# A change to a kernel

A Trainium2 kernel in raw Bass. Each change is traced through the code before it is run; then its result is given, and at the end why.

## The inputs

From the reference program:

~~~python
D_MODEL = 1024
BATCH = 1
SEQ = 256
DEPTH = 2
CHUNK = 64
N_MIXERS = 2
N_HEADS = 16
HEAD_DIM = D_MODEL // N_HEADS
IDX_HEADS = 8
IDX_DIM = 64
TOPK_MAX = 256
Q_BLOCK = 128
ATTN_SPLITS = (D_MODEL, 2 * D_MODEL, 3 * D_MODEL,
               3 * D_MODEL + IDX_HEADS * IDX_DIM,
               3 * D_MODEL + IDX_HEADS * IDX_DIM + IDX_DIM)
ATTN_PROJ = 3 * D_MODEL + IDX_HEADS * IDX_DIM + IDX_DIM + IDX_HEADS
SSM_WIDTH = D_MODEL
SSM_GROUP = 16
SSM_GROUPS = SSM_WIDTH // SSM_GROUP
SSM_STATE = 64
SSM_GROUP_BLOCK = 16
D_FF = 2816
CONV_WIDTH = 3
EPS = 1e-6
kernel_name = 'hybrid_dsa_s5_convffn_adaln'
_drawn_inputs = setup_inputs
def setup_inputs(seed: int = 0) -> dict:
    key = jax.random.key(seed)
    ks = jax.random.split(key, 24)
    f32 = jnp.float32
    n_attn = (DEPTH + 1) // 2
    n_ssm = DEPTH // 2
    G, P, GS = SSM_GROUPS, SSM_STATE, SSM_GROUP
    def nrm(k, shape, std):
        return std * jax.random.normal(k, shape, f32)
    lam_im_base = math.pi * jnp.arange(P, dtype=f32)
    return {
        'x': nrm(ks[0], (BATCH, SEQ, D_MODEL), 1.0),
        'c': nrm(ks[1], (BATCH, D_MODEL), 1.0),
        'mod_w': nrm(ks[2], (DEPTH, D_MODEL, 6 * D_MODEL), 0.5 * D_MODEL ** -0.5),
        'mod_b': nrm(ks[3], (DEPTH, 6 * D_MODEL), 0.02),
        'norm_mix_g': 1.0 + nrm(ks[4], (DEPTH, D_MODEL), 0.02),
        'norm_ffn_g': 1.0 + nrm(ks[5], (DEPTH, D_MODEL), 0.02),
        'attn_w_in': nrm(ks[6], (n_attn, D_MODEL, ATTN_PROJ), D_MODEL ** -0.5),
        'attn_w_out': nrm(ks[7], (n_attn, D_MODEL, D_MODEL), D_MODEL ** -0.5),
        'ssm_w_in': nrm(ks[8], (n_ssm, D_MODEL, SSM_WIDTH), D_MODEL ** -0.5),
        'ssm_lam_re': -0.5 + nrm(ks[9], (n_ssm, G, P), 0.01),
        'ssm_lam_im': lam_im_base + nrm(ks[10], (n_ssm, G, P), 0.01),
        'ssm_log_dt': jax.random.uniform(ks[11], (n_ssm, G), f32,
                                         minval=math.log(1e-3), maxval=math.log(1e-1)),
        'ssm_b_re': nrm(ks[12], (n_ssm, G, P, GS), (2.0 * GS) ** -0.5),
        'ssm_b_im': nrm(ks[13], (n_ssm, G, P, GS), (2.0 * GS) ** -0.5),
        'ssm_c_re': nrm(ks[14], (n_ssm, G, GS, P), 0.5),
        'ssm_c_im': nrm(ks[15], (n_ssm, G, GS, P), 0.5),
        'ssm_d': nrm(ks[16], (n_ssm, G, GS), 1.0),
        'ssm_w_glu': nrm(ks[17], (n_ssm, SSM_WIDTH, 2 * D_MODEL), SSM_WIDTH ** -0.5),
        'ffn_w_up': nrm(ks[18], (DEPTH, D_MODEL, 2 * D_FF), D_MODEL ** -0.5),
        'ffn_conv_w': nrm(ks[19], (DEPTH, CONV_WIDTH, 2 * D_FF), CONV_WIDTH ** -0.5),
        'ffn_conv_b': nrm(ks[20], (DEPTH, 2 * D_FF), 0.02),
        'ffn_w_down': nrm(ks[21], (DEPTH, D_FF, D_MODEL), D_FF ** -0.5),
        'final_g': 1.0 + nrm(ks[22], (D_MODEL,), 0.02),
    }
def setup_inputs(seed=0):
    import zlib
    import numpy as np
    out = dict(_drawn_inputs(seed))
    spreads = {}
    factors = {'norm_mix_g': 2.717,
     'norm_ffn_g': 6.643,
     'ssm_lam_re': 200.0,
     'ffn_conv_b': 7.192,
     'final_g': 24.568,
     'ssm_lam_im': 64.0,
     'ssm_log_dt': 64.0,
     'ssm_b_re': 64.0,
     'ssm_b_im': 64.0,
     'ssm_c_re': 64.0,
     'ssm_c_im': 64.0}
    for name, (base, spread) in spreads.items():
        noise = np.random.default_rng([zlib.crc32(name.encode()), seed]).standard_normal(out[name].shape)
        drawn = base * np.exp(spread * noise) if base else spread * noise
        out[name] = __import__('jax').numpy.asarray(drawn.astype(out[name].dtype))
    for name, factor in factors.items():
        out[name] = (out[name] * factor).astype(out[name].dtype)
    return out
~~~

## The kernel

This version passes the check below. Parts that the changes do not touch are left out, as marked.

~~~python
from contextlib import ExitStack
import numpy as np
import concourse.bass as bass
from concourse import mybir
from concourse.bass import ds
F32 = mybir.dt.float32
F32R = mybir.dt.float32r
ALU = mybir.AluOpType
ACT = mybir.ActivationFunctionType
AX = mybir.AxisListType
P = 128
D = 1024
KT = D // P
T = 256
HEADS, HD = 16, 64
# ... lines 16 to 21 left out
RAW, SPL = 6, 3
N_IN = 30
N_OUT = KT
# ... lines 25 to 28 left out
W_OUT = W_IN + N_IN
W_FFN0 = W_OUT + N_OUT
W_SIN = W_FFN0 + N_FFN
W_GLU = W_SIN + N_SIN
W_FFN1 = W_GLU + N_GLU
N_SLOTS = W_FFN1 + N_FFN
S_KI, S_WI, S_QI, S_Q, S_K, S_V = 0, 1, 2, 6, 14, 22
# ... lines 36 to 41 stand in the diff
TWO_PI = 6.283185307179586
ROUND = 12582912.0
C1, C2 = 6.28125, 0.0019350051879882812
# ... lines 45 to 51 left out
def build(nc, t):
    with ExitStack() as ctx:
        def sb(name, shape, dt=F32):
            return ctx.enter_context(nc.sbuf_tensor(name, shape, dt))
        def sem(name):
            return ctx.enter_context(nc.semaphore(name))
# ... lines 58 to 63 left out
        mraw = sb("mraw", [P, MS, 1024])
        gm = sb("gm", [P, 512])
        tmp8 = sb("tmp8", [P, KT * T])
# ... lines 67 to 77 left out
        modc = sb("modc", [P, 2 * 48])
        modb = sb("modb", [P, 2 * 48])
# ... lines 80 to 86 left out
        slope = sb("slope", [P, HEADS])
        epsc = sb("epsc", [P, 1])
        sides = sb("sides", [P, 2])
# ... lines 90 to 95 stand in the diff
            return a
        cur = [0]
        qkv = carve(cur, N_IN * T).rearrange("p (n t) -> p n t", n=N_IN)
# ... lines 99 to 130 left out
        kbd = mraw[:].rearrange("p a (m l n) -> p (a m) l n", m=2, l=LCH)
# ... lines 132 to 134 left out
        va = tmp8[:, 0:512].rearrange("p (q r j) -> p q r j", q=4, r=2)
        vb = tmp8[:, 512:1024].rearrange("p (q r j) -> p q r j", q=4, r=2)
        ust = tmp8[:, 1024:1536].rearrange("p (a q j) -> p a q j", a=2, q=4)
        g2_f = tmp8[:, 1536:2048]
# ... lines 139 to 144 left out
        mslot = ([mraw[:, s, :] for s in range(MS)],
                 [tmp8[:, 0:1024], tmp8[:, 1024:2048], ffn[:, 0:1024], ffn[:, 1024:2048]])
        early = arena[:, 0:3 * MS * 1024].rearrange("p (s n) -> p s n", n=1024)
# ... lines 148 to 167 left out
        m_early = [sem(f"m_early{j}") for j in range(3 * MS)]
# ... lines 169 to 171 left out
        m_loaded = [sem(f"m_loaded{j}") for j in range(MS)]
        m_late = [sem(f"m_late{j}") for j in range(3)]
        m_odd = [sem(f"m_odd{j}") for j in range(MS)]
        hi_ready, lo_ready, slot_used = sem("hi_ready"), sem("lo_ready"), sem("slot_used")
        first_hi, first_lo, first_used = sem("first_hi"), sem("first_lo"), sem("first_used")
        ones_in = sem("ones_in")
# ... lines 178 to 183 stand in the diff
        set_up = sem("set_up")
        cond_ready = sem("cond_ready")
        prm_v, prm_a = sem("prm_v"), sem("prm_a")
# ... lines 187 to 189 left out
        act_hi, act_lo = sem("act_hi"), sem("act_lo")
# ... lines 191 to 220 left out
        def _(sp_):
            def load_w(n, i=0, free=True):
                if free:
                    sp_.wait_ge(lo_ready, n + RAW * i - RAW + 1)
                sp_.dma_start(raw[:, n % RAW, :], t["w"][n + RAW * i, :, :]).then_inc(w_loaded[n % RAW], 16)
# ... lines 226 to 232 stand in the diff
            def load_half(n, h):
                sp_.dma_start(raw_half[:, n, h, :], t["w"][n, :, 512 * h:512 * h + 512]).then_inc(
                    (w_first, w_loaded)[h][n], 16)
            def load_early(c):
                for s in range((c - 1) * MS, c * MS):
                    sp_.dma_start(early[:, s, :], t["mw"][MS + s, :, :]).then_inc(m_early[s], 16)
            for k in range(0, KT, 2):
                sp_.dma_start(x[:, k:k + 2, :], t["x"][:, k:k + 2, :]).then_inc(x_in, 16)
            load_m(0)
# ... lines 242 to 248 left out
            for dst, name in ((conv[:], "conv"), (dcol[:], "dcol"), (slope[:], "slope"), (ndist, "ndist"), (sides[:], "sides")):
                sp_.dma_start(dst, t[name]).then_inc(small_in, 16)
            load_m(4)
            with sp_.Fori(0, 4) as i:
                for n in range(RAW, 2 * RAW):
                    load_w(n, i)
            for n in range(W_OUT, W_OUT + RAW):
                load_w(n)
            def load_att(c, i=0):
                for s in range(MS):
                    sp_.wait_ge(mod_used, (c - 2 + 2 * i) * MS + s + 1)
                    sp_.dma_start(mslot[c % 2][s], t["mw"][(c + 2 * i) * MS + s, :, :]).then_inc((m_loaded, m_odd)[c % 2][s], 16)
            with sp_.Fori(0, 3) as i:
                load_att(C_ATT + 2, i)
                load_att(C_ATT + 3, i)
            load_att(C_OUT)
            for n in range(W_OUT + RAW, W_OUT + KT):
                load_w(n)
            sp_.wait_ge(pv_done, PAIRS)
            for s in range(MS):
# ... lines 269 to 282 stand in the diff
            for c in range(2):
                for s in range(MS):
                    load_w(W_GLU + RAW + 3 + MS * c + s)
                    sp_.dma_start(last[:, MS * c + s, :], t["mw"][(C_GLU + c) * MS + s, :, :]).then_inc(m_late[1 + c], 16)
            first = W_GLU + RAW + 3 + 2 * MS
            loops = (N_SLOTS - first) // RAW
            with sp_.Fori(0, loops) as i:
                for n in range(first, first + RAW):
                    load_w(n, i)
            for n in range(first + RAW * loops, N_SLOTS):
                load_w(n)
            for m in range(KT):
                sp_.wait_ge(fin_ready, m + 1)
                sp_.dma_start(t["out"][:, m, :], tmp[:, m, :]).then_inc(out_done, 16)
            sp_.wait_ge(out_done, 16 * KT)
        @block.tensor
        def _(pe):
# ... lines 300 to 304 left out
            def project(out, n, i=0, phase=None):
                pe.wait_ge(lo_ready, n + RAW * i + 1)
                for k in range(KT):
                    if phase is not None:
                        pe.wait_ge(act_lo, KT * phase + k + 1)
                    mm = three(out, n, k * P, hh[:, k, :], hl[:, k, :], k == 0, k == KT - 1)
                mm.then_inc(slot_used, 1)
# ... lines 312 to 318 stand in the diff
                        src = late[:, s, :]
                        pe.wait_ge(m_late[0], 16 * MS)
                    elif c >= C_GLU:
# ... lines 322 to 328 stand in the diff
                        src = early[:, (c - 1) * MS + s, :]
                        pe.wait_ge(m_early[(c - 1) * MS + s], 16)
                    elif not odd:
                        pe.wait_ge(m_loaded[s], 16 * (c // 2 + i))
                    else:
                        src = mslot[1][s]
                        pe.wait_ge(m_odd[s], 16 * ((c - 3) // 2 + i))
                    for kk in range(2):
                        k = 2 * s + kk
                        j = k % 4
                        mm = pe.matmul(gv[32 * j:32 * j + 2, :], cond[:, k, 1 - odd:3 - odd],
                                       src[:, kk * 512:kk * 512 + 512], start=(k < 4 and not odd),
# ... lines 341 to 347 stand in the diff
                    if pair < 2:
                        mm = pe.matmul(misc[:, 2 * q:2 * q + 2], gm[:, q * P:(q + 1) * P], picks[:], start=True, stop=True)
                    else:
                        mm = pe.transpose(misc[:, q * P:(q + 1) * P], gm[:, q * P:(q + 1) * P], ident[:])
                mm.then_inc(cols_done, 1)
            def open_bank(bank):
                pe.matmul(bank, zrow[:, 0:P], zrow[:], start=True, stop=True, skip_group_check=True)
            def part(out, n, tiles, phase):
                pe.wait_ge(lo_ready, n + 1)
                for k in tiles:
                    pe.wait_ge(act_lo, KT * phase + k + 1)
# ... lines 359 to 361 left out
            def project_two(outs, n, phase, opened=False, tiles=range(KT)):
                pe.wait_ge(lo_ready, n + 2)
                for k in tiles:
                    pe.wait_ge(act_lo, KT * phase + k + 1)
# ... lines 366 to 372 left out
                open_bank(acc[:, 0, :])
            def open_rest():
                for b in range(1, 4):
# ... lines 376 to 382 stand in the diff
                        filler()
                    pe.wait_ge(sq_ready, KT * n + k + 1)
                    mm = pe.matmul(misc[32 * (k % 4):32 * (k % 4) + 1, T:2 * T], ones[:, 0:1], tmp[:, k, :],
# ... lines 386 to 403 left out
            def half(n, h):
                pe.wait_ge((first_lo, lo_ready)[h], n + 1)
                for kk in range(4):
                    k = 4 * h + kk
                    pe.wait_ge(act_lo, k + 1)
# ... lines 409 to 415 left out
            norm(0, 0, None)
            pe.wait_ge(cond_ready, 1)
            gemv(0)
            spread_root(0, misc[:, T:2 * T])
            gemv(1)
            columns(0)
            half(0, 0)
            pe.wait_ge(gm_ready, 1)
            gemv(2)
# ... lines 425 to 447 left out
            pe.wait_ge(mod_col, C_PROJ // 2)
# ... lines 449 to 468 left out
            def scores(p, a):
                pe.wait_ge(stage_ready, 6 if isinstance(p, int) and p < 2 else 3 * (p + 1))
# ... lines 471 to 481 left out
            def turn(p, a):
                pe.wait_ge(p_ready, 4 * (p + 1))
                pe.wait_ge(act_lo, KT + p)
# ... lines 485 to 488 left out
            def values(p, a):
                pe.wait_ge(tr_out, p + 1)
                pe.wait_ge(v_ready, p + 1)
                for e in range(2):
                    rows = slice(HD * e, HD * e + HD)
# ... lines 494 to 520 left out
            for p in range(5, PAIRS):
                if p + 2 < PAIRS:
                    scores(p + 2, p % 2)
                if p == PAIRS - 1:
                    pe.wait_ge(v_ready, p)
                    part(acc[:, 0, 0:T], W_OUT, range(6), 1)
                turn(p, p % 2)
                if p == PAIRS - 1:
                    part(acc[:, 1, 0:T], W_OUT + 1, range(4), 1)
# ... lines 530 to 532 left out
                if p + 2 < PAIRS:
                    gemv(C_ATT + p + 2)
            part(acc[:, 1, 0:T], W_OUT + 1, range(4, 6), 1)
# ... lines 536 to 540 left out
            norm(1, C_OUT // 2, misc[:, T:2 * T], open_rest, open_first, lambda: gemv(C_OUT))
            gemv(C_OUT + 1)
            def ffn_phase(layer, base, phase):
# ... lines 544 to 555 left out
                project_two((up[:, 0, 0:T], up[:, 0, T:2 * T]), base, phase, opened=True)
                up_step(1, base + 2)
                def two_steps(i, pair=None):
                    for h in range(2):
                        n = base + 4 + 3 * h
                        pe.wait_ge(conv_s, 4 * (FT * layer + 2 * i + h + 1))
                        up_step(h, n, i)
                        down_step(h, n + 2, i, 2 * i + h)
# ... lines 564 to 579 stand in the diff
                        two_steps(i)
                down_step(0, base + 64, 0, 20)
                down_step(1, base + 65, 0, 21, last=True)
            ffn_phase(0, W_FFN0, 2)
            def lag_kernels(mts):
                for mt in mts:
                    for q in range(4):
                        pair = mt * 4 + q
                        for r in range(2):
                            mm = pe.matmul(up[32 * q:32 * q + 32, mt // 4, (mt % 4) * P:(mt % 4 + 1) * P],
                                           bpow[:, r, pair, LCH - 1, :], cpow[:, :, r, pair * 32:pair * 32 + 32],
# ... lines 591 to 593 left out
            lag_kernels(range(0, 5))
            norm(2, C_SIN // 2, misc[:, T:2 * T], lambda: lag_kernels(range(5, KT - 1)))
            gemv(C_SIN)
# ... lines 597 to 603 stand in the diff
                for r, bank in ((0, gv), (1, misc)):
                    for q in range(4):
                        mm = pe.transpose(bank[:, q * P:(q + 1) * P], bpow_r[:, r, (4 * mt + q) * P:(4 * mt + q + 1) * P],
# ... lines 607 to 636 left out
            def emit(mt):
# ... lines 638 to 641 left out
                for l in range(LCH):
                    for r in range(2):
                        for q in range(4):
                            pair = mt * 4 + q
                            mm = pe.matmul(y[32 * q:32 * q + 32, :, l], cpow[:, (l + 1) % 4, r, pair * 32:pair * 32 + 32],
# ... lines 647 to 669 left out
            for m in range(KT):
                for g in range(2):
                    if m >= 2:
                        pe.wait_ge(glu_s, m - 1)
                    if m == 0 and g == 0:
                        project_two((acc[:, 0, 0:T], acc[:, 1, 0:T]), W_GLU, 4, tiles=range(KT - 3, KT - 2))
                        part(acc[:, 2, 0:T], W_GLU + 2, range(KT - 2), 4)
                        project_two((acc[:, 0, 0:T], acc[:, 1, 0:T]), W_GLU, 4, tiles=range(KT - 2, KT))
                    elif m == 1 and g == 0:
                        part(acc[:, 2, 0:T], W_GLU + 2, range(KT - 2, KT), 4)
                        pe.wait_ge(bt_dve, KT)
                        columns(C_SIN // 2)
# ... lines 682 to 684 left out
            norm(3, C_GLU // 2, misc[:, T:2 * T], open_rest, open_first, lambda: gemv(C_GLU))
            gemv(C_GLU + 1)
            ffn_phase(1, W_FFN1, 5)
            norm(4, CH, misc[:, T:2 * T])
        @block.scalar
        def _(act):
            def split_hi(n, i=0, ring=True):
                act.wait_ge(w_loaded[n % RAW], 16 * (n // RAW + 1 + i))
                if ring:
# ... lines 694 to 702 stand in the diff
                    act.dma_start(mslot[c % 2][s], t["mw"][(c + i) * MS + s, :, :]).then_inc((m_loaded, m_odd)[c % 2][s], 16)
            def square(norm, k):
                if norm == 0:
                    if k % 2 == 0:
                        act.wait_ge(x_in, 64)
                else:
                    act.wait_ge(x_upd, KT * (norm - 1) + k + 1)
                act.activation(tmp[:, k, :], x[:, k, :], ACT.Square).then_inc(sq_ready, 1)
# ... lines 711 to 717 stand in the diff
            def fetch_root():
                act.activation(idle[:], epsc[:], ACT.Sqrt)
            def norm_hi(norm, phase, sh, row=None):
                for k in range(KT):
                    if k == KT - 2 and row is not None:
                        row_out(row)
                    act.wait_ge(hp_ready, KT * norm + k + 1)
                    act.activation(hh[:, k, :], tmp[:, k, :], ACT.Identity, bias=modc[:, sh + k:sh + k + 1]).then_inc(act_hi, 1)
# ... lines 726 to 729 left out
            act.activation(cond[:, :, 1], craw[:], ACT.Silu).then_inc(cond_ready, 1)
# ... lines 731 to 746 left out
            def first_in(k):
                act.wait_ge(hp_ready, k + 1)
                sh = 4 + k if k < 4 else 8 + k
                act.activation(hh[:, k, :], tmp[:, k, :], ACT.Identity, bias=modc[:, sh:sh + 1]).then_inc(act_hi, 1)
            act.wait_ge(csum, 1)
            row_out(0)
            first_half(0, 0)
            first_half(1, 0)
            act.wait_ge(mod_col, 1)
# ... lines 756 to 762 left out
            act.wait_ge(mod_col, 2)
# ... lines 764 to 767 left out
            for n in range(RAW):
# ... lines 769 to 773 left out
                if n == 3:
                    act.wait_ge(act_lo, KT)
                    load_m(C_PROJ + 1)
                    act.wait_ge(mod_used, MS * (C_PROJ + 1))
                    load_m(C_PROJ + 2)
            def tile_out(n, i=0):
                act.wait_ge(slot_used, n + RAW * i + 1)
                act.activation(qkv_f[:, ds((n + RAW * i) * T, T)], up[:, n % 2, 0:T], ACT.Copy).then_inc(qkv_ready, 1)
# ... lines 782 to 803 left out
            def exps(p, a):
                act.wait_ge(mx_ready, 2 * (p + 1))
                for e in range(2):
                    act.activation(sp[:, a, e, 0:T], sp[:, a, e, 0:T], ACT.Exp, bias=nmx[:, a, e:e + 1],
                                   accum_out=rs[:, a, e:e + 1]).then_inc(exp_done, 1)
                    act.activation(sp[:, a, e, T:T + P], sp[:, a, e, T:T + P], ACT.Exp,
                                   bias=nmx[:, a, 2 + e:3 + e], accum_out=rs[:, a, 2 + e:3 + e]).then_inc(exp_done, 1)
# ... lines 811 to 853 left out
            def ffn_phase(layer, base):
                def chain_a(par, s, need):
                    act.wait_ge(slot_used, need)
                    for e in range(2):
                        act.activation(cb[:, par, e, :], up[:, par, e * T:(e + 1) * T], ACT.Identity,
                                       scale=conv[:, layer, 2, ds(s + e * FT, 1)],
                                       bias=conv[:, layer, 3, ds(s + e * FT, 1)]).then_inc(tap, 1)
                def chain_b(par, s, cnt, down_used=None):
                    act.wait_ge(conv_s, 4 * (cnt + 1))
                    act.activation(sg[:, par, :], cb[:, par, 1, :], ACT.Silu).then_inc(sg_ready, 1)
                    act.wait_ge(am, cnt + 1)
                    if down_used is not None:
# ... lines 866 to 868 left out
                def step(h, s, c, i=0, extra=None):
                    chain_a(h, s, c + RAW * i)
                    if extra is not None:
                        row_out(*extra)
                    if c + 2 < N_SLOTS:
                        split_hi(c + 2, i)
                    chain_b(h, s, off + s, c + 1 + RAW * i)
                    if c + 4 < base + N_FFN:
                        split_hi(c + 3, i)
                        split_hi(c + 4, i)
                    if layer == 0 and s in pads:
                        pad(*pads[s])
                split_hi(base + 3)
                chain_a(0, 0, base + 2)
                split_hi(base + 4)
                chain_b(0, 0, off)
                split_hi(base + 5)
                chain_a(1, 1, base + 4)
                split_hi(base + 6)
                chain_b(1, 1, off + 1)
                split_hi(base + 7)
                def two_steps(i, extra=None):
# ... lines 891 to 902 stand in the diff
                        two_steps(i)
# ... lines 904 to 909 stand in the diff
            fetch_root()
            for k in range(KT):
                square(2, k)
            root(2)
            split_hi(W_SIN + 2)
            norm_hi(2, 3, 56, C_SIN // 2)
            def lags_out():
                act.wait_ge(k_done, 1)
                act.wait_ge(kz, 1)
                for q in (1, 3):
                    rows = slice(32 * q, 32 * q + 32)
                    act.activation(kbd[rows, :, :, 32 * q:32 * q + 32],
                                   up[rows, :, :].rearrange("p b (m l n) -> p (b m) l n", m=4, l=LCH),
                                   ACT.Copy).then_inc(k_out, 1)
            def rho_out(mt):
# ... lines 925 to 927 left out
                rows = rtab[:].rearrange("p (q r j) -> p q r j", q=4, r=2)[:, :, :, 1:NJ]
                act.activation(rows, rho.unsqueeze(2).unsqueeze(3).broadcast_to([P, 4, 2, NJ - 1]),
# ... lines 930 to 989 left out
        def _(dve):
            def split_lo(n, i=0):
                dve.wait_ge(hi_ready, n + RAW * i + 1)
# ... lines 993 to 1003 stand in the diff
                dve.tensor_tensor(modc[:, ds(8 * (pair + i), 8)].rearrange("p (e q) -> p q e", e=2),
                                  misc[:, 0:8].rearrange("p (q e) -> p q e", e=2),
                                  modb[:, ds(8 * (pair + i), 8)].rearrange("p (e q) -> p q e", e=2),
                                  ALU.add).then_inc(mod_col, 1)
            def scale_columns(norm, sc):
                dve.wait_ge(mod_col, (sc + 8) // 8)
                dve.scalar_tensor_tensor(amul[:, norm, :], modc[:, sc:sc + KT], 1.0, gains[:, norm, :],
                                         ALU.add, ALU.mult).then_inc(amul_ready, 1)
            def normalise(norm):
                dve.wait_ge(rt_ready, norm + 1)
                dve.reciprocal(rt[:], rt[:]).then_inc(ri_norm, 1)
            def scaled(norm, k, spread=misc[:, T:2 * T]):
                dve.scalar_tensor_tensor(tmp[:, k, :], x[:, k, :], amul[:, norm, k:k + 1], spread,
                                         ALU.mult, ALU.mult).then_inc(hp_ready, 1)
            def low_in(k, phase, sh):
                dve.wait_ge(act_hi, KT * phase + k + 1)
                dve.scalar_tensor_tensor(hl[:, k, :], tmp[:, k, :], modc[:, sh + k:sh + k + 1],
                                         hh[:, k, :].bitcast(F32), ALU.add, ALU.subtract).then_inc(act_lo, 1)
            def norm_out(norm, phase, sh, third=None):
                dve.wait_ge(amul_ready, norm + 2)
                dve.wait_ge(rstd_ready, norm + 1)
                scaled(norm, 0)
                scaled(norm, 1)
                for k in range(KT):
                    low_in(k, phase, sh)
                    if k + 2 < KT:
                        scaled(norm, k + 2)
                    if k == 3 and third is not None:
# ... lines 1032 to 1038 left out
            def step(ins):
                ins.then_inc(prm_v, 1)
                np_[0] += 1
                dve.wait_ge(prm_v, np_[0])
# ... lines 1043 to 1099 left out
            def first_scale(h):
                dve.wait_ge(mod_col, h + 1)
                dve.scalar_tensor_tensor(amul[:, 0, 4 * h:4 * h + 4], modc[:, 8 * h:8 * h + 4], 1.0,
                                         gains[:, 0, 4 * h:4 * h + 4], ALU.add, ALU.mult).then_inc(amul_ready, 1)
            def first_low(k):
                sh = 4 + k if k < 4 else 8 + k
                dve.wait_ge(act_hi, k + 1)
                dve.scalar_tensor_tensor(hl[:, k, :], tmp[:, k, :], modc[:, sh:sh + 1],
                                         hh[:, k, :].bitcast(F32), ALU.add, ALU.subtract).then_inc(act_lo, 1)
# ... lines 1109 to 1139 left out
            for step, (qt, keys, off) in enumerate(((1, T, 0), (0, P, T))):
                dve.wait_ge(idx_relu, step + 1)
                for h in range(IH):
# ... lines 1143 to 1146 left out
                    else:
                        dve.wait_ge(idx_acc, step * 8 + h)
                        dve.scalar_tensor_tensor(out, r, wit[:, qt, h:h + 1], out, ALU.mult, ALU.add).then_inc(idx_acc, 1)
# ... lines 1150 to 1189 left out
            def masked(p, a):
                for e in range(2):
                    dve.scalar_tensor_tensor(bm[:, a, e, :], ndist, slope[:, ds(2 * p + e, 1)], msk,
                                             ALU.mult, ALU.add).then_inc(bias_ready, 1)
# ... lines 1194 to 1196 left out
                for e in range(2):
                    dve.wait_ge(bias_ready, 2 * p + e + 1)
                    dve.scalar_tensor_tensor(sp[:, a, e, :], acc[:, 2 * a + e, 0:384], HD ** -0.5, bm[:, a, e, :],
                                             ALU.mult, ALU.add).then_inc(sp_ready, 1)
# ... lines 1201 to 1216 left out
            def out_low(p):
                dve.wait_ge(act_hi, KT + p + 1)
                dve.tensor_tensor(hl_f[:, ds(p * T, T)].rearrange("p (b t) -> p b t", b=2), up[:, :, 384:512],
                                  hh_f[:, ds(p * T, T)].bitcast(F32).rearrange("p (b t) -> p b t", b=2),
                                  ALU.subtract).then_inc(act_lo, 1)
# ... lines 1222 to 1251 left out
            dve.wait_ge(mod_col, CH // 2)
            def residual(psum, k, gate):
                dve.scalar_tensor_tensor(x[:, k, :], psum, modc[:, gate + k:gate + k + 1], x[:, k, :],
                                         ALU.mult, ALU.add).then_inc(x_upd, 1)
# ... lines 1256 to 1261 left out
            norm_out(1, 2, 24, W_FFN0 + 2)
            def ffn_phase(layer, base):
                def conv_rest(par, s, cnt):
                    dve.wait_ge(tap, 2 * (cnt + 1))
                    for back in range(2):
                        for e in range(2):
                            if back:
                                dve.wait_ge(conv_s, 4 * cnt + e + 1)
                            w = conv[:, layer, 1 - back, ds(s + e * FT, 1)]
                            dve.scalar_tensor_tensor(cb[:, par, e, 1 + back:T], up[:, par, e * T:e * T + T - 1 - back], w,
                                                     cb[:, par, e, 1 + back:T], ALU.mult, ALU.add).then_inc(conv_s, 1)
                def gate(par, cnt):
                    dve.wait_ge(sg_ready, cnt + 1)
                    dve.tensor_tensor(ab[:, par, :], sg[:, par, :], cb[:, par, 0, :], ALU.mult).then_inc(am, 1)
                def low(par, cnt):
                    dve.wait_ge(a_hi, cnt + 1)
# ... lines 1278 to 1287 stand in the diff
                        col_out(*extra)
                    if c + 4 < base + N_FFN:
                        split_lo(c + 3, i)
                        split_lo(c + 4, i)
                split_lo(base + 3)
                conv_rest(0, 0, off)
                split_lo(base + 4)
                gate(0, off)
                low(0, off)
                split_lo(base + 5)
                conv_rest(1, 1, off + 1)
                split_lo(base + 6)
# ... lines 1300 to 1315 stand in the diff
                        two_steps(i)
                for h in range(2):
                    step(h, 20 + h, base + 60 + 3 * h)
# ... lines 1319 to 1321 left out
                for k in range(KT):
                    if k < KT - 2:
                        dve.wait_ge(fold_done, 3 * layer + k // 2 + 1)
                    else:
                        dve.wait_ge(slot_used, base + N_FFN)
                    residual(acc[:, k // 2, (k % 2) * T:(k % 2 + 1) * T], k, 48 * layer + 40)
            ffn_phase(0, W_FFN0)
# ... lines 1329 to 1332 left out
            def lags_out():
                dve.wait_ge(k_done, 1)
                dve.wait_ge(kz, 1)
                for q in (0, 2):
                    rows = slice(32 * q, 32 * q + 32)
                    dve.tensor_copy(kbd[rows, :, :, 32 * q:32 * q + 32],
                                    up[rows, :, :].rearrange("p b (m l n) -> p (b m) l n", m=4, l=LCH)).then_inc(k_out, 1)
            dve.wait_ge(tab_ready, 1)
            def turn_in(mt):
# ... lines 1342 to 1344 left out
                pairs = slice(4 * mt, 4 * mt + 4)
                v = acc[:, 2 + mt % 2, :].rearrange("p (q r j) -> p q r j", q=4, r=2)
                shape = [P, 4, 2, NJ]
                dve.tensor_tensor(va, v, tcos_v[:, pairs, :].unsqueeze(2).broadcast_to(shape), ALU.mult).then_inc(v_read, 1)
                dve.tensor_tensor(vb, v, tsin_v[:, pairs, :].unsqueeze(2).broadcast_to(shape), ALU.mult).then_inc(v_read, 1)
                dve.wait_ge(v_read, 2 * mt + 2)
                dve.tensor_tensor(va[:, :, 0, :], va[:, :, 0, :], vb[:, :, 1, :], ALU.add).then_inc(g_ready, 1)
# ... lines 1352 to 1356 left out
                dve.tensor_tensor_scan(g2_f, rtab[:], tmp8[:, 0:512], 0.0, ALU.mult, ALU.add).then_inc(g2_ready, 1)
            def skip(mt):
# ... lines 1359 to 1361 left out
                dve.scalar_tensor_tensor(yv[:, mt % 2, :], ffn[:, mt * T:(mt + 1) * T], dcol[:, mt:mt + 1],
                                         up[:, mt % 2, 0:T], ALU.mult, ALU.add).then_inc(yv_ready, 1)
            def low(mt):
                dve.wait_ge(act_hi, 4 * KT + mt + 1)
                dve.tensor_tensor(hl[:, mt, :], yg[:, mt, :], hh[:, mt, :].bitcast(F32),
                                  ALU.subtract).then_inc(act_lo, 1)
            def turn_last():
                dve.wait_ge(g2_ready, KT)
                pairs = slice(4 * (KT - 1), 4 * KT)
                dve.tensor_tensor(va[:, :, 0, :], g2[:, 0], tcos_v[:, pairs, :], ALU.mult).then_inc(rot_last, 1)
                dve.tensor_tensor(vb[:, :, 0, :], g2[:, 1], tsin_v[:, pairs, :], ALU.mult).then_inc(rot_last, 1)
# ... lines 1373 to 1410 left out
            for m in range(KT):
# ... lines 1412 to 1419 left out
                dve.scalar_tensor_tensor(x[:, m, :], ab[:, m % 2, :], modc[:, 64 + m:65 + m], x[:, m, :],
                                         ALU.mult, ALU.add).then_inc(x_upd, 1)
# ... lines 1422 to 1432 left out
        def _(pool):
# ... lines 1434 to 1442 left out
            with pool.Fori(1, PAIRS // 2) as i:
                for a in range(2):
                    pool.wait_ge(s_done, 2 * i + a - 1)
                    for j, s in enumerate((S_Q, S_K, S_V)):
                        pool.tensor_copy(stage[:, a, j, :], qkv_f[:, ds((s + a + 2 * i) * T, T)]).then_inc(stage_ready, 1)
            cnt = [0]
            def step(ins):
                ins.then_inc(pw, 1)
                cnt[0] += 1
                pool.wait_ge(pw, cnt[0])
# ... lines 1453 to 1459 left out
            def times(dst, src, re, im, minus_im, free=0):
                ops = (ALU.subtract, ALU.add) if not minus_im else (ALU.add, ALU.subtract)
                pace()
                step(pool.tensor_tensor(w3(t1), src[:, 0], wide(re), ALU.mult))
                pace()
                step(pool.tensor_tensor(w3(t2), src[:, 1], wide(im), ALU.mult))
# ... lines 1466 to 1470 left out
                step(pool.tensor_tensor(w3(t1), src[:, 1], wide(re), ALU.mult))
                pace()
                step(pool.tensor_tensor(w3(t2), src[:, 0], wide(im), ALU.mult))
                pace()
                step(pool.tensor_tensor(dst[:, 1], w3(t1), w3(t2), ops[1]))
            pool.wait_ge(act_lo, 16)
# ... lines 1477 to 1494 left out
            step(pool.tensor_tensor(w3(t1), turn_x[:, 0], wide("are"), ALU.mult))
            step(pool.tensor_tensor(w3(t2), turn_x[:, 1], wide("aim"), ALU.mult))
            step(pool.tensor_tensor(w3(t1), w3(t1), w3(t2), ALU.add))
# ... lines 1498 to 1504 stand in the diff
            step(pool.memset(hst[:, :, :, 0:1], 0.0))
            pool.wait_ge(tab_ready, 1)
            for mt in range(KT - 1):
                pool.wait_ge(g2_ready, mt + 1)
                pairs = slice(4 * mt, 4 * mt + 4)
                sh4 = [P, 2, 4, NJ]
                pool.tensor_tensor(rot1, g2, tcos_v[:, pairs, :].unsqueeze(1).broadcast_to(sh4), ALU.mult).then_inc(rot_s, 1)
                pool.tensor_tensor(rot2, g2, tsin_v[:, pairs, :].unsqueeze(1).broadcast_to(sh4), ALU.mult).then_inc(rot_s, 1)
# ... lines 1513 to 1517 left out
                pool.tensor_tensor(hst[:, 1, :, 1:NJ], rot1[:, 1, :, 0:NJ - 1], rot2[:, 0, :, 0:NJ - 1],
                                   ALU.add).then_inc(h_ready, 1)
                pool.wait_ge(h_ready, 2 * mt + 2)
            pool.wait_ge(g2_ready, KT)
            pairs = slice(4 * (KT - 1), 4 * KT)
            pool.tensor_tensor(rot1[:, 1], g2[:, 1], tcos_v[:, pairs, :], ALU.mult).then_inc(rot_s, 1)
            pool.tensor_tensor(rot2[:, 0], g2[:, 0], tsin_v[:, pairs, :], ALU.mult).then_inc(rot_s, 1)
            pool.wait_ge(rot_s, 2 * KT)
            pool.wait_ge(y_done, KT - 1)
            pool.tensor_tensor(hst[:, 1, :, 1:NJ], rot1[:, 1, :, 0:NJ - 1], rot2[:, 0, :, 0:NJ - 1],
                               ALU.add).then_inc(h_ready, 1)
# ... lines 1529 to 1535 left out
def _weights(a):
    k, m = a.shape
    return a.reshape(k // P, P, m // P, P).transpose(2, 1, 0, 3).reshape(m // P, P, k * P // P)
def _ffn_weights(up, down):
    u, d = _weights(up), down.reshape(FT, P, D)
# ... lines 1541 to 1544 left out
def _columns(a):
    a = a.reshape(*a.shape[:-1], a.shape[-1] // P, P)
    return np.moveaxis(a, -1, 0)
def _pairs(a):
    return a.reshape(PR, 2, 64).transpose(1, 2, 0).reshape(P, PR)
def _blocks(a):
    return a.reshape(PR, 2, 64, 16).transpose(1, 2, 0, 3).reshape(P, 512)
def layout(i):
    f = np.float32
    w_in = i["attn_w_in"][0]
    qi0 = 3 * D
    ki0 = qi0 + IH * HD
    ki, wi = w_in[:, ki0:ki0 + HD], w_in[:, ki0 + HD:]
    w_first = np.concatenate([ki, ki, wi, np.zeros((D, P - IH), f), w_in[:, qi0:ki0], w_in[:, 0:qi0]], axis=1)
    glu = _weights(i["ssm_w_glu"][0])
    glu = glu.reshape(2, KT, P, D)[::-1].transpose(1, 0, 2, 3).reshape(N_GLU, P, D)
# ... lines 1561 to 1563 left out
    order = [1, 0, 2, 3, 4, 5]
    mod_w = i["mod_w"].reshape(2, D, 6, D)[:, :, order].reshape(2, D, CH, 512)
    mod_b = i["mod_b"].reshape(2, 6, D)[:, order].reshape(2, CH, 512)
    first = [0, 2, 1, 3, *range(4, CH)]
# ... lines 1568 to 1573 stand in the diff
    slopes = (2.0 ** (-8.0 * np.arange(1, HEADS + 1, dtype=f) / HEADS)).astype(f)
    return {
        "w": np.stack(stream),
# ... lines 1577 to 1582 stand in the diff
        "picks": np.stack([np.arange(P) % 32 == 0, np.arange(P) % 32 == 1], axis=1).astype(f),
        "prm": np.stack([_pairs(i["ssm_lam_re"][0]), _pairs(i["ssm_lam_im"][0]),
                         _pairs(np.repeat(i["ssm_log_dt"][0][:, None], 64, axis=1))], axis=1),
        "conv": _columns(conv),
        "gains": _columns(np.stack([i["norm_mix_g"][0], i["norm_ffn_g"][0], i["norm_mix_g"][1], i["norm_ffn_g"][1],
                                    i["final_g"]])),
        "dcol": _columns(i["ssm_d"][0].reshape(D)),
        "jrow": np.repeat(np.arange(NJ, dtype=f)[None], P, axis=0),
        "slope": np.repeat(slopes[None], P, axis=0),
        "sides": np.stack([np.arange(P) < 64, np.arange(P) >= 64], axis=1).astype(f),
        "epsc": np.full((P, 1), EPS, f),
# ... lines 1594 to 1599 left out
def kernel(**inputs):
# ... lines 1601 to 1603 left out
    given = {k: np.asarray(v) for k, v in inputs.items()}
    arrays, tensors = {}, {}
    for name, a in layout(given).items():
        a = np.ascontiguousarray(a)
# ... lines 1608 to 1613 left out
    return np.ascontiguousarray(y.transpose(1, 0, 2).reshape(D, T).T).reshape(1, T, D)
~~~

## The check

Each version is built for the chip and then run in the instruction-level simulator with its race detector on. The run must end, and the outputs must be finite and agree with the reference within bounds. A version can fail by a data race, a semaphore race, a deadlock, NaN or inf, wrong values, a read of memory that it has not written, or a refusal by the build. The simulator fills memory that was never written with NaN and refuses most reads of bytes that still belong to an earlier tile. The race detector takes semaphore waits and drains, with what follows from them, as order. Queue order serves between TensorE's matmuls and transposes, except in the row-tile case below; on another engine it does not order a compute instruction's write after an earlier compute instruction's read, whatever the distance. It also counts as data races, when nothing orders them, two engines on one PSUM bank and 32-partition quadrant, reads included; two matmuls from different row tiles of one tiling mode into one bank and quadrant; and two Pool instructions in which different Q7 cores both read or both write the same 16 partitions, the cores being counted from each operand's start partition. A wait on an engine's compute instruction covers its earlier compute instructions. Most reads of SBUF or PSUM bytes last written under another tensor's name are refused, padding included.

## Change 1, to the kernel above

~~~diff
--- before.py
+++ after.py
@@ -36,6 +36,11 @@
 CH = 6 * D // 512
 MS = 4
 C_PROJ, C_ATT, C_OUT, C_FFN, C_SIN, C_GLU = 4, 6, 14, 16, 21, 22
+DOTS = 4
+def made(c):
+    return c - DOTS if isinstance(c, int) and c >= C_FFN + DOTS else c
+def rows(pair):
+    return pair - DOTS // 2 if isinstance(pair, int) and 2 * pair >= C_FFN + DOTS else pair
 LCH = 4
 NJ = T // LCH
 PR = 32
@@ -90,6 +95,7 @@
         idle = sb("idle", [P, 1])
         zrow = sb("zrow", [1, 512], mybir.dt.bfloat16)
         tmp = tmp8[:].rearrange("p (k t) -> p k t", k=KT)
+        crow = tmp8[:, 0:1024]
         def carve(cursor, n):
             a = arena[:, cursor[0]:cursor[0] + n]
             cursor[0] += n
@@ -178,6 +184,7 @@
         w_first = [sem(f"w_first{j}") for j in range(RAW)]
         mod_used = sem("mod_used")
         gm_ready = sem("gm_ready")
+        crow_in, crow_ready, dot_done = sem("crow_in"), sem("crow_ready"), sem("dot_done")
         cols_done, part_sum = sem("cols_done"), sem("part_sum")
         mod_col = sem("mod_col")
         amul_ready = sem("amul_ready")
@@ -226,7 +233,7 @@
             def load_m(c, i=0, own=None):
                 for s in range(MS):
                     if own is not None:
-                        sp_.wait_ge(mod_used, own * MS + s + 1)
+                        sp_.wait_ge(mod_used, made(own) * MS + s + 1)
                     elif not (isinstance(c, int) and isinstance(i, int) and c + i == 0):
                         sp_.wait_ge(mod_used, (c + i - 1) * MS + s + 1)
                     sp_.dma_start(mraw[:, s, :], t["mw"][(c + i) * MS + s, :, :]).then_inc(m_loaded[s], 16)
@@ -269,14 +276,26 @@
                 sp_.dma_start(late[:, s, :], t["mw"][(C_OUT + 1) * MS + s, :, :]).then_inc(m_late[0], 16)
             for n in range(W_FFN0, W_FFN0 + RAW):
                 load_w(n)
-            load_m(C_FFN, own=C_OUT)
-            with sp_.Fori(0, 4) as i:
-                for n in range(W_FFN0 + RAW, W_FFN0 + 3 * RAW):
-                    load_w(n, 2 * i)
-                load_m(C_FFN + 1, i)
-            for n in range(W_FFN0 + 9 * RAW, W_FFN0 + 11 * RAW):
+            load_m(C_SIN - 1, own=C_OUT)
+            sp_.wait_ge(act_lo, 3 * KT)
+            sp_.dma_start(crow, t["condrow"]).then_inc(crow_in, 16)
+            for n in range(W_FFN0 + RAW, W_FFN0 + 2 * RAW):
                 load_w(n)
-            load_m(C_SIN)
+            load_m(C_FFN, own=C_SIN - 1)
+            for n in range(W_FFN0 + 2 * RAW, W_FFN0 + 3 * RAW + 3):
+                load_w(n)
+            with sp_.Fori(0, DOTS - 1) as i:
+                for s in range(MS):
+                    sp_.wait_ge(dot_done, MS * i + s + 1)
+                    sp_.dma_start(mraw[:, s, :], t["mw"][(C_FFN + 1 + i) * MS + s, :, :]).then_inc(m_loaded[s], 16)
+                    for n in range(3 * s, 3 * s + 3):
+                        load_w(W_FFN0 + 3 * RAW + 3 + n, 2 * i)
+            for s in range(MS):
+                if s < 3:
+                    for n in range(3 * s, 3 * s + 3):
+                        load_w(W_FFN0 + 9 * RAW + 3 + n)
+                sp_.wait_ge(dot_done, MS * (DOTS - 1) + s + 1)
+                sp_.dma_start(mraw[:, s, :], t["mw"][C_SIN * MS + s, :, :]).then_inc(m_loaded[s], 16)
             for n in range(W_SIN, W_GLU + RAW + 3):
                 load_w(n)
             sp_.wait_ge(y_done, KT)
@@ -312,7 +331,7 @@
             def gemv(c, i=0, slots=range(MS)):
                 odd = c % 2
                 if c >= 2 and not odd and slots[0] == 0:
-                    pe.wait_ge(gm_ready, c // 2 + i)
+                    pe.wait_ge(gm_ready, rows(c // 2) + i)
                 for s in slots:
                     src = mraw[:, s, :]
                     if c == C_OUT + 1:
@@ -322,7 +341,7 @@
                         src = last[:, MS * (c - C_GLU) + s, :]
                         pe.wait_ge(m_late[1 + c - C_GLU], 16 * MS)
                     elif c >= C_FFN:
-                        pe.wait_ge(m_loaded[s], 16 * (c - C_FFN // 2 + 2 * i))
+                        pe.wait_ge(m_loaded[s], 16 * (C_FFN // 2 if c < C_SIN else C_FFN // 2 + 1 + DOTS))
                     elif c == 0:
                         pe.wait_ge(m_loaded[s], 16)
                     elif c < 4:
@@ -341,7 +360,7 @@
                                        stop=(k >= 4 and odd == 1), skip_group_check=True)
                     mm.then_inc(mod_used, 1)
             def columns(pair, i=0):
-                pe.wait_ge(gm_ready, pair + i + 1)
+                pe.wait_ge(gm_ready, rows(pair) + i + 1)
                 if pair:
                     pe.wait_ge(mod_col, pair + i)
                 for q in range(4):
@@ -376,7 +395,7 @@
                     open_bank(acc[:, b, :])
             def norm(n, pairs, spread, meanwhile=None, first=None, filler=None):
                 if pairs:
-                    pe.wait_ge(gm_ready, pairs)
+                    pe.wait_ge(gm_ready, rows(pairs))
                     pe.wait_ge(mod_col, pairs)
                 for k in range(KT):
                     if filler and k == KT - 1:
@@ -564,16 +583,10 @@
                         if pair is not None and h == 0:
                             columns(*pair)
                 if layer == 0:
+                    gemv(C_SIN - 1)
                     two_steps(0, (C_OUT // 2, 0))
-                    with pe.Fori(0, 2) as i:
-                        gemv(C_FFN, i)
-                        two_steps(4 * i + 1)
-                        two_steps(4 * i + 2)
-                        gemv(C_FFN + 1, i)
-                        two_steps(4 * i + 3, (C_FFN // 2, i))
-                        two_steps(4 * i + 4)
-                    gemv(C_SIN - 1)
-                    two_steps(9)
+                    with pe.Fori(1, 10) as i:
+                        two_steps(i)
                 else:
                     two_steps(0, (C_GLU // 2, 0))
                     with pe.Fori(1, 10) as i:
@@ -597,7 +610,7 @@
             lag_kernels(range(KT - 1, KT)).then_inc(k_done, 1)
             def transpose_b(mt):
                 if mt == 0:
-                    pe.wait_ge(gm_ready, C_GLU // 2)
+                    pe.wait_ge(gm_ready, rows(C_GLU // 2))
                 if mt:
                     pe.wait_ge(bt_act, mt)
                     pe.wait_ge(bt_dve, mt)
@@ -694,9 +707,9 @@
                     act.wait_ge(slot_used, n + RAW * i - SPL + 1)
                 act.activation(whi[:, n % SPL, :], raw[:, n % RAW, :], ACT.Copy).then_inc(hi_ready, 1)
             def row_out(pair, i=0):
-                act.wait_ge(mod_used, 2 * MS * (pair + i + 1))
+                act.wait_ge(mod_used, 2 * MS * (rows(pair) + i + 1))
                 if pair:
-                    act.wait_ge(cols_done, pair + i)
+                    act.wait_ge(cols_done, rows(pair) + i)
                 act.activation(gm[:], gv[:], ACT.Copy).then_inc(gm_ready, 1)
             def load_m(c, i=0):
                 for s in range(MS):
@@ -711,7 +724,7 @@
             def root(norm):
                 act.wait_ge(ssum, norm + 1)
                 if norm:
-                    act.wait_ge(cols_done, (0, C_OUT // 2, C_SIN // 2, C_GLU // 2, CH)[norm])
+                    act.wait_ge(cols_done, rows((0, C_OUT // 2, C_SIN // 2, C_GLU // 2, CH)[norm]))
                 act.activation(gm[:, 0:T], misc[:, T:2 * T], ACT.Copy).then_inc(sum_row, 1)
                 act.wait_ge(csum, norm + 1)
                 act.activation(rt[:], misc[:, 8:10], ACT.Sqrt, scale=1.0 / D, bias=epsc[:, 0:1]).then_inc(rt_ready, 1)
@@ -891,12 +904,11 @@
                     for h in range(2):
                         step(h, 2 * i + 2 + h, base + 6 + 3 * h, i, extra if h == 0 else None)
                 if layer == 0:
-                    two_steps(0, (C_OUT // 2, 0))
-                    for i in range(2):
-                        two_steps(4 * i + 1)
-                        two_steps(4 * i + 2)
-                        two_steps(4 * i + 3, (C_FFN // 2, i))
-                        two_steps(4 * i + 4)
+                    two_steps(0)
+                    act.wait_ge(crow_in, 16)
+                    act.activation(crow, crow, ACT.Silu).then_inc(crow_ready, 1)
+                    for i in range(1, 9):
+                        two_steps(i)
                 else:
                     two_steps(0, (C_GLU // 2, 0))
                     with act.Fori(1, 9) as i:
@@ -904,6 +916,7 @@
                 for h in range(2):
                     step(h, 20 + h, base + 60 + 3 * h)
             act.wait_ge(small_in, 16 * N_SMALL)
+            row_out(C_OUT // 2)
             ffn_phase(0, W_FFN0)
             split_hi(W_SIN)
             split_hi(W_SIN + 1)
@@ -993,11 +1006,11 @@
                 dve.tensor_tensor(wlo[:, n % SPL, :], raw[:, n % RAW, :], whi[:, n % SPL, :].bitcast(F32),
                                   ALU.subtract).then_inc(lo_ready, 1)
             def col_out(pair, i=0):
-                dve.wait_ge(cols_done, pair + i + 1)
+                dve.wait_ge(cols_done, rows(pair) + i + 1)
                 if pair >= 2:
                     parts = misc[:].rearrange("p (q j r) -> p r q j", q=4, j=4)[:, 0:2, :, :]
                     dve.tensor_reduce(gsum[:].rearrange("p (e q) -> p e q", e=2), parts, AX.X, ALU.add).then_inc(part_sum, 1)
-                    dve.wait_ge(part_sum, pair + i - 1)
+                    dve.wait_ge(part_sum, rows(pair) + i - 1)
                     dve.tensor_tensor(modc[:, ds(8 * (pair + i), 8)], gsum[:], modb[:, ds(8 * (pair + i), 8)],
                                       ALU.add).then_inc(mod_col, 1)
                     return
@@ -1278,10 +1291,22 @@
                     dve.tensor_tensor(al[:, par, :], ab[:, par, :], ah[:, par, :].bitcast(F32),
                                       ALU.subtract).then_inc(a_lo, 1)
                 off = FT * layer
-                def step(h, s, c, i=0, extra=None):
+                def dot(n, i):
+                    dve.wait_ge(m_loaded[n % MS], 16 * (C_FFN // 2 + 1 + n // MS + 2 * i))
+                    dve.wait_ge(crow_ready, 1)
+                    src = mraw[:, n % MS, :]
+                    dve.scalar_tensor_tensor(src, src, 1.0, crow, ALU.mult, ALU.mult,
+                                             accum_out=modc[:, ds(4 * C_FFN + n + 8 * i, 1)]).then_inc(dot_done, 1)
+                    if n == 7:
+                        dve.wait_ge(dot_done, 8 * (i + 1))
+                        pair = modc[:, ds(4 * C_FFN + 8 * i, 8)]
+                        dve.tensor_tensor(pair, pair, modb[:, ds(4 * C_FFN + 8 * i, 8)], ALU.add).then_inc(mod_col, 1)
+                def step(h, s, c, i=0, extra=None, product=None):
                     conv_rest(h, s, off + s)
                     if c + 2 < N_SLOTS:
                         split_lo(c + 2, i)
+                    if product is not None:
+                        dot(*product)
                     gate(h, off + s)
                     low(h, off + s)
                     if extra is not None:
@@ -1300,16 +1325,15 @@
                 gate(1, off + 1)
                 low(1, off + 1)
                 split_lo(base + 7)
-                def two_steps(i, extra=None):
+                def two_steps(i, extra=None, product=None):
                     for h in range(2):
-                        step(h, 2 * i + 2 + h, base + 6 + 3 * h, i, extra if h else None)
+                        step(h, 2 * i + 2 + h, base + 6 + 3 * h, i, extra if h else None,
+                             product and (product[0] + h, product[1]))
                 if layer == 0:
                     two_steps(0, (C_OUT // 2, 0))
                     with dve.Fori(0, 2) as i:
-                        two_steps(4 * i + 1)
-                        two_steps(4 * i + 2)
-                        two_steps(4 * i + 3, (C_FFN // 2, i))
-                        two_steps(4 * i + 4)
+                        for j in range(4):
+                            two_steps(4 * i + 1 + j, None, (2 * j, i))
                 else:
                     two_steps(0, (C_GLU // 2, 0))
                     with dve.Fori(1, 9) as i:
@@ -1498,7 +1522,7 @@
             step(pool.tensor_tensor(turn_x[:, 1], turn_x[:, 1], wide("are"), ALU.mult))
             step(pool.tensor_tensor(w3(t2), turn_x[:, 0], wide("aim"), ALU.mult))
             step(pool.tensor_tensor(w3(t2), turn_x[:, 1], w3(t2), ALU.subtract))
-            pool.wait_ge(mod_used, C_GLU * MS)
+            pool.wait_ge(mod_used, made(C_GLU) * MS)
             pool.memset(mraw[:].rearrange("p a b -> p (a b)"), 0.0).then_inc(kz, 1)
             assert cnt[0] == PW_ALL
             pool.wait_ge(padded, 2 * N_POW + 2)
@@ -1568,6 +1592,9 @@
     mod_w = np.stack([mod_w[0][:, first], mod_w[1]]).reshape(2, D, 6 * D)
     mod_b = np.stack([mod_b[0][first], mod_b[1]]).reshape(2, 6 * D)
     mw = mod_w.reshape(2, MS, 2, P, CH, 512).transpose(0, 4, 1, 3, 2, 5).reshape(2 * CH * MS, P, 1024)
+    for c in range(C_FFN, C_FFN + DOTS):
+        part = mod_w[c // CH][:, 512 * (c % CH):512 * (c % CH) + 512]
+        mw[c * MS:(c + 1) * MS] = part.T.reshape(MS, P, D)
     q = np.arange(P)[:, None]
     ndist = -np.abs(np.concatenate([q + P - np.arange(T)[None], q - np.arange(P)[None]], axis=1)).astype(f)
     conv = np.concatenate([i["ffn_conv_w"], i["ffn_conv_b"][:, None]], axis=1)
@@ -1577,6 +1604,7 @@
         "mw": mw,
         "x": i["x"][0].T.reshape(KT, P, T).transpose(1, 0, 2),
         "cond": _columns(i["c"][0]),
+        "condrow": np.repeat(i["c"][0][None], P, axis=0),
         "modb": _columns(mod_b).reshape(P, 96),
         "ident": np.eye(P, dtype=f),
         "ones": np.ones((P, P), f),
~~~

### Trace

1. Hunks in order.
- Constants: `DOTS`, `made(c)` and `rows(pair)` renumber counts.
- `crow` is a view of `tmp8[:, 0:1024]`; three new semaphores appear.
- SP: `load_m` uses `made`. The FFN-0 order becomes chunk 20, `crow`, weights, chunk 16, weights, then chunks 17 to 19 and 21 paced by `dot_done`.
- PE: `gemv`, `columns`, `norm` and `transpose_b` waits change; `gemv(16..19)` and `columns(8, 9)` go; `gemv(20)` moves before `two_steps(0)`.
- ACT: `row_out` and `root` counts change; `row_out(7)` moves before `ffn_phase(0)`; a Silu on `crow` is added.
- DVE: `col_out` counts change; `dot` is added, using `mraw`, `crow` and `modc`.
- Pool: the `kz` wait uses `made`.
- Host: four chunks of `mw` are transposed; `condrow` is added.

2. Renumbering. CH = 12, so `made(20)` = 16, `made(22)` = 18, `rows(7)` = 7, `rows(10)` = 8, `rows(11)` = 9, `rows(12)` = 10. The gemvs are now 0..15, 20, 21, 22, 23.
- `row_out(7)` waits `mod_used` 64, met by sixteen gemvs, and makes `gm_ready` 8.
- `gemv(20)` waits `gm_ready` 8. `row_out(10)` waits `mod_used` 72, met by 18 gemvs, and makes `gm_ready` 9. `row_out(11)` waits 80 and makes 10.
- `cols_done`: `columns(7)` gives 8, `columns(10)` 9, `columns(11)` 10. `root(2)`, `root(3)` and `root(4)` wait 8, 9 and 10.
- `part_sum`: pairs 2..7 give 6, pair 10 waits 7, pair 11 waits 8. All agree.

3. `mod_col`. `col_out(7)` gives 8. In `dot`, n == 7 increments once per trip: 9 and 10. `norm(2, 10)` waits 10, `columns(10)` waits 10, and its `col_out` gives 11 for `norm(3, 11)`. `scale_columns` at column 80 asks (80+8)//8 = 11. The count stays whole.

4. `m_loaded` per slot. Earlier even loads are chunks 0, 4, 6, 8, 10, 12 and 14, seven in all, consistent with the wait `16 * (c // 2 + i)`. Chunk 20 is the eighth: PE waits 16 × 8. DVE waits 16 × (9 + n//4 + 2i): 9, 10, 11, 12 for chunks 16..19. Chunk 21 is the thirteenth: 8 + 1 + 4 = 13. Can two increments satisfy one wait? Chunk 16 follows `mod_used` 65+s from `gemv(20)`; chunks 17..19 follow `dot_done` 4i+s+1; chunk 21 follows 13+s. Each load follows consumption of its predecessor, so no.

5. `mraw` overwrites. `dot` writes its product back into `src`; the next DMA waits for that dot. `gemv(21)` waits for its DMA, and Pool's memset waits `mod_used` 72, which follows `gemv(21)`. The chain orders all of them.

6. Could SP's new interleaving deadlock? Weights base+0..5 are loaded earlier; 6..11 need splits up to base+5, in DVE's prelude. Chunk 16 needs `gemv(20)`, which sits after PE's prelude and needs `row_out(7)`, now ahead of ACT's phase. That in turn needs `gemv(15)`, ahead of PE's phase, and `cols_done` 7, implied by the `mod_col` 7 in `norm(1, ...)`. No cycle there. Loads 12..20 need splits up to base+14.

7. Number dots d = 0..15. Dot d lies in `two_steps(1 + d//2)`, half d%2, after split base+8+6t+3h = base+14+3d. After dot d, SP loads chunk data for dot d+4 and weights base+21+3d..23+3d, needing splits up to base+17+3d: exactly the split issued before dot d+1. First: dot 0 enables 21..23, needing 15..17; DVE splits 15 and 16 after dot 0 and 17 before dot 1. Middle: dot 6 enables 39..41, needing 33..35; 35 = 14+21 comes before dot 7. Last of the loop: dot 11 enables 54..56, needing 48..50; 50 comes before dot 12. Tail: 57..59 need 53 (before dot 13), then SP waits `dot_done` 13; 60..62 need 56 (before dot 14); 63..65 need 59 (before dot 15); s = 3 waits 16. Dots 12..15 use chunk 19, loaded after dots 8..11. The weights reach base+65 and W_SIN follows.

8. Does `crow_ready` block? ACT waits `crow_in` after `two_steps(0)`. SP issues that DMA after `act_lo` 24 and chunk 20, whose condition is `gemv(14)` in norm 1. DVE's first dot is in `two_steps(1)`, after taps that ACT emits after the Silu. No cycle.

9. `tmp8` reuse. `act_lo` 24 means all eight phase-2 `low_in` reads of `tmp` ended, each after the matching ACT read through `act_hi`. The `scaled` writes are earlier on DVE, and PE's reads of the squares precede them through the norm chain. The DMA, the Silu and the dots are ordered by `crow_in` and `crow_ready`. The next visible writer is `square(2, k)`, waiting `x_upd` 9+k; those residuals follow every dot on DVE, whose instruction completion covers earlier ones. `va` and `vb` come later still. Where Pool's `t1`, `t2` and `turn_x` live is left out. The bytes stay under the name `tmp8`.

10. `gv` and `gm`. Early `row_out(7)` overwrites `gm`, which held norm 1's sum row. PE read that before `gemv(15)`, and `mod_used` 64 covers it. `gemv(20)` opens `gv` only after `gm_ready` 8, so ACT's read cannot meet it on the bank. The partial sum stays until `gemv(21)`; no printed line in the phase writes `gv`. `transpose_b` waits `gm_ready` 9. The Trainium skill's PSUM page says a first matmul clears bits over its bank and quadrants; nothing printed opens `gv` between the two.

11. Values. `part.T.reshape(MS, P, D)` puts output 128s+p on partition p of slot s, with contraction in natural order; `condrow` holds c in that order and ACT applies Silu. Chunk c lands at column 4c+s = 64+n+8i, matching both `modb` (layer·48 + tile) and `col_out`'s `(e q)` layout. `mod_w` is the reordered array, and `c // CH` = 1 picks layer 1. The transposed-and-reshaped `mw` is a copy, so assignment is safe. Does the accumulator sum rather than multiply? The skill describes ScalarE's accumulator as adding; for this Vector form it states no reduction, leaving a small open point. All operands are fp32 in SBUF from partition 0. The bias add waits `dot_done` 8(i+1), closing the same-engine read-after-write hazard the Trainium skill's VectorE page warns of.

12. Trip counts. PE runs 0 and 1..9; ACT 0, 1..8 and the final two halves; DVE 0, then 4i+1+j = 1..8, and the final two halves. Name `rows`: the printed local assignments sit inside other helpers, so none visible shadows it for its callers.

13. Weighing: no printed line gives a fault. The riskiest new access is the `crow` DMA into `tmp8`, closed by `sp_.wait_ge(act_lo, 3 * KT)` before it and by `square`'s `x_upd` wait after it. The SP/DVE pacing is tight but meets at each dot. The remaining doubt is the accumulator's rule and unseen uses of `tmp8`. The forecast is a pass.

Verdict before the run: it passes the check (chance of passing: 82 in 100).

### Result

The version passed the check. It also gave the right result on a Trainium2 chip.

## Why change 1 passed

A near version deadlocked:

~~~text
DeadlockException: Deadlock detected!
simulate(): machine quiescent with 53 timeline(s) still parked — deadlock:
  core 0 I-2035: parked on SemWait { wait: SyncWait { sync_type: semaphore, id: 127, ant_name: Some("m_loaded0"), wait_mode: sem_ge_imm, wait_value: Some(144), wait_reg: None }, receive_overhead_ns: 29 }
  core 0 I-329: parked on SemWait { wait: SyncWait { sync_type: semaphore, id: 151, ant_name: Some("mod_used"), wait_mode: sem_ge_imm, wait_value: Some(65), wait_reg: None }, receive_overhead_ns: 0 }
[cut]
~~~

From that version to this one:

~~~diff
--- before.py
+++ after.py
@@ -342,5 +342,5 @@
                         pe.wait_ge(m_late[1 + c - C_GLU], 16 * MS)
                     elif c >= C_FFN:
-                        pe.wait_ge(m_loaded[s], 16 * (C_FFN // 2 + 1 if c < C_SIN else C_FFN // 2 + 2 + DOTS))
+                        pe.wait_ge(m_loaded[s], 16 * (C_FFN // 2 if c < C_SIN else C_FFN // 2 + 1 + DOTS))
                     elif c == 0:
                         pe.wait_ge(m_loaded[s], 16)
@@ -1293,5 +1293,5 @@
                 off = FT * layer
                 def dot(n, i):
-                    dve.wait_ge(m_loaded[n % MS], 16 * (C_FFN // 2 + 2 + n // MS + 2 * i))
+                    dve.wait_ge(m_loaded[n % MS], 16 * (C_FFN // 2 + 1 + n // MS + 2 * i))
                     dve.wait_ge(crow_ready, 1)
                     src = mraw[:, n % MS, :]
~~~

The near version broke at the per-slot count on `m_loaded`. The slots of `mraw` have seven earlier loads, chunks 0, 4, 6, 8, 10, 12 and 14. `load_m(C_SIN - 1, own=C_OUT)` makes chunk 20 the eighth, so the increments reach 16 × 8 = 128. `gemv(20)` waits `16 * (C_FFN // 2 ...)`, which is 128. Then `load_m(C_FFN, own=C_SIN - 1)` brings chunk 16 as the ninth load, and it waits `mod_used` at `made(20) * MS + s + 1`, 65 for slot 0. `dot` waits for 9, 10, 11 and 12 loads over its trips, and `gemv(21)` for 13.

The near version asked for one load more in each of these `m_loaded` waits. Its message shows a wait for `m_loaded0` at 144 = 16 × 9. Among the printed waits only `gemv(20)` asks that there; the first `dot` would ask 160. It also shows `mod_used` at 65, which among the printed waits is SP's wait ahead of chunk 16 for slot 0. That ninth load needs the first `mod_used` increment of `gemv(20)`, which in turn waits for the ninth load, so neither moves.

The rule comes from the code: where one semaphore counts all the loads of a slot and no others, a wait's constant must equal 16 times the loads of that slot issued before any load that depends on the waiting instruction. The message confirms the cycle.

The trace in hindsight. The forecast was right. Step 4 decided it: chunk 20 is the eighth load, the dots wait for 9 to 12, and chunk 21 is the thirteenth. Steps 6 and 7 add that SP's waits for splits close no cycle; at dot 6 the loads 39 to 41 need split 35, issued before dot 7. Step 13 named the `crow` DMA as riskiest, while the near run points to the load count that step 4 had closed. The result settles the doubt in step 11, that `accum_out` sums here, and the doubt in step 9 about left-out uses of `tmp8` for this schedule. Step 12's remark on the name `rows` and step 9's on Pool's buffers rested partly on left-out lines.

To carry over. When a change reorders loads that share a ring of slots and a semaphore, list every load of one slot in issue order and check each wait's constant against that ordinal, and check that the load meeting it does not itself wait on the waiter.
